# A change to a kernel

A Trainium2 kernel in raw Bass. Each change is traced through the code before it is run; then its result is given, and at the end why.

## The inputs

From the reference program:

~~~python
D_MODEL = 2048
BATCH = 1
SEQ = 256
DEPTH = 2
N_A_LAYERS = DEPTH // 2
N_B_LAYERS = DEPTH - N_A_LAYERS
SSM_WIDTH = D_MODEL // 2
SSM_GROUP = 16
SSM_GROUPS = SSM_WIDTH // SSM_GROUP
SSM_STATE = 64
DT_MIN = 0.001
DT_MAX = 0.1
N_HEADS = 16
HEAD_DIM = 128
N_KV_HEADS = 4
HEADS_PER_KV = N_HEADS // N_KV_HEADS
ATTN_WIDTH = N_HEADS * HEAD_DIM
KV_WIDTH = N_KV_HEADS * HEAD_DIM
N_BRANCH = 3
CMP_BLOCK = 32
CMP_STRIDE = 16
SEL_BLOCK = 64
N_SELECT = 16
WINDOW = 512
Q_BLOCK = 64
B_IN_WIDTH = ATTN_WIDTH * (1 + N_BRANCH) + N_BRANCH * N_HEADS
LN_EPS = 1e-5
DEEPNORM_ALPHA = (2 * DEPTH) ** 0.25
DEEPNORM_BETA = (8 * DEPTH) ** -0.25
MASK_VALUE = -1e30
FORCE_SCORE = 1e6
DEPTH_2 = 1
DIFF_WIDTH = D_MODEL // 2
SB_WIDTH = D_MODEL - DIFF_WIDTH
DIFF_QK_DIM = 64
DIFF_V_DIM = 2 * DIFF_QK_DIM
DIFF_HEADS = DIFF_WIDTH // DIFF_V_DIM
SB_HEAD_DIM = 128
SB_HEADS = SB_WIDTH // SB_HEAD_DIM
D_FF = 4 * D_MODEL
ROPE_THETA = 500000.0
ROPE_FRACTION_DEN = 4
BLOCK_Q = 128
def setup_inputs(seed=0):
    out = dict(first_inputs(seed))
    for name, value in second_inputs(seed + 1).items():
        if name != "x":
            out[name + "_2"] = value
    return out
def setup_inputs(seed=0):
    import zlib
    import numpy as np
    out = dict(_drawn_inputs(seed))
    spreads = {}
    factors = {'a_lam_re': 64.0,
     'a_b_re': 3.596,
     'a_b_im': 3.661,
     'a_c_re': 3.674,
     'a_c_im': 3.496,
     'a_b_glu': 38.178,
     'cmp_pos_k': 61.542,
     'cmp_pos_v': 8.0,
     'lambda_q1_2': 8.0,
     'lambda_k1_2': 8.0}
    for name, (base, spread) in spreads.items():
        noise = np.random.default_rng([zlib.crc32(name.encode()), seed]).standard_normal(out[name].shape)
        drawn = base * np.exp(spread * noise) if base else spread * noise
        out[name] = jnp.asarray(drawn.astype(out[name].dtype))
    for name, factor in factors.items():
        out[name] = (out[name] * factor).astype(out[name].dtype)
    return out
~~~

## The kernel

This version passes the check below. Parts that the changes do not touch are left out, as marked.

~~~python
import math
import numpy as np
import concourse.bass as bass
from concourse import mybir
F32 = mybir.dt.float32
F32R = mybir.dt.float32r
ALU = mybir.AluOpType
ACT = mybir.ActivationFunctionType
AX_X = mybir.AxisListType.X
P = 128
TOK = 256
NT = TOK // P
DM = 2048
KT = DM // P
COLS = 512
SLOTS = 8
# ... lines 17 to 20 left out
NST = 32
PH, NB = 4, TOK // 4
QST = NST // 4
HEADS, KVH, HD = 16, 4, 128
NCMP, CSTRIDE, CBLOCK = 15, 16, 32
# ... lines 26 to 33 left out
PI_B = float(np.float32(TWO_PI - PI_A - (TWO_PI - PI_A) % (2.0 ** -20)))
PI_C = float(np.float32(TWO_PI - PI_A - PI_B))
# ... lines 36 to 41 left out
U_BOUT, U_QKV, U_WOUT, U_MLP = 30, 34, 46, 50
G_AIN, G_GLU, G_AOUT, G_KV, G_NSA = 0, 4, 6, 10, 16
G_BOUT, G_QKV, G_WOUT, G_MLP = 32, 36, 48, 52
N_UNITS = 82
LAST_ROOT, LAST_TILE = 6, 3
OUT_ORDER = ([(c, k) for c in range(2) for k in range(6)] + [(c, k) for k in (6, 7) for c in range(2)]
             + [(c, k) for c in (2, 3) for k in range(SLOTS)])
OUT_DONE = [15, 16, 24, 32]
# ... lines 50 to 55 stand in the diff
        self.eng, self.sem, self.base, self.n = eng, sem, 0, 0
    def inc(self, ins):
        ins.then_inc(self.sem, 1)
        self.n += 1
        return self.base + self.n
    def wait(self, value=None):
        self.eng.wait_ge(self.sem, self.base + self.n if value is None else value)
    def link(self, ins):
        self.inc(ins)
# ... lines 65 to 71 stand in the diff
CONST_W = _at
CONST_FIRST = P + 16
def constants():
    c = np.zeros((P, CONST_W), np.float32)
    def put(name, value):
        at, width = _CONST[name]
        c[:, at:at + width] = value.reshape(P, width)
    row, col = np.arange(P)[:, None], np.arange(P)[None, :]
    put("ident", (row == col).astype(np.float32))
    diagonal = np.where(col <= row, 0.0, NEG).astype(np.float32)
    put("causal", np.concatenate([diagonal, np.zeros((P, P), np.float32), diagonal], axis=1))
# ... lines 83 to 101 stand in the diff
    n = np.arange(16)[None, None, :]
    valid = (n * CSTRIDE + CBLOCK - 1 <= t) & (n < NCMP)
    put("cmp_valid", valid.astype(np.float32))
    put("cmp_bias", np.where(valid, 0.0, NEG).astype(np.float32))
    put("steps", np.broadcast_to(PH * np.concatenate([np.arange(8), 8 * np.arange(8)]).astype(np.float32), (P, 16)))
    return c
def build(nc, ins, out):
# ... lines 109 to 112 left out
    def at(name, shape, dt, offset):
        return nc.alloc_sbuf_tensor_at(name, shape, dt, offset=offset)
    def sem(name):
        return ctx.enter_context(nc.semaphore(name))
    K1 = 1024
    RAW = at("raw", [P, SLOTS, 2, COLS], F32, base)
    WHL = at("w_high_low", [P, 2, SPLIT, 2, COLS], F32R, base + 32 * K1)
    WH, WL = (WHL[:, part, :, :, :] for part in range(2))
    XX = at("x_high_low", [P, KT, 2, TOK], F32R, base + 64 * K1)
    XH, XL = (XX[:, :, part, :] for part in range(2))
    X = at("x_rows", [P, NT, DM], F32, base + 96 * K1)
    HH = at("h_high", [P, KT, TOK], F32R, base + 112 * K1)
    HL = at("h_low", [P, KT, TOK], F32R, base + 128 * K1)
    placed = {}
    def region(start, limit):
        place = [start]
        def take(name, shape, dt=F32):
            size = int(np.prod(shape[1:])) * 4
            t = at(name, shape, dt, base + place[0])
            placed[name] = base + place[0]
# ... lines 133 to 136 left out
    END = 207 * K1 + 500
# ... lines 138 to 140 left out
    PT = small("param_cols", [P, 2, P])
    TMP = small("transposed_tmp", [P, 2, 2, TOK])
    def const(name):
        a, w = _CONST[name]
        return CST[:, a:a + w]
# ... lines 146 to 156 left out
    HNC = small("head_gains", [P, 2])
# ... lines 158 to 165 left out
    KD = ssm("tap_blocks", [P, 2, 3, P])
# ... lines 167 to 172 left out
    UP = [at(f"u_phases{i}", [P, QST, NB], F32, placed["y_cols"] + (4 + 2 * i) * K1) for i in range(2)]
# ... lines 174 to 196 left out
    KVC = at("kv_cmp", [P, 2, 2, CSTRIDE, TOK // CSTRIDE, 2, KVH], F32R, base + 112 * K1)
# ... lines 198 to 214 left out
    GT = at("gate_cols", [P, TOK], F32, placed["probs"])
    GW = at("gate_w", [P, KT, GATES], F32, base + kv_end)
    GWS = [at("gate_w_high", [P, KT, GATES], F32R, base + kv_end + 3 * K1),
           at("gate_w_low", [P, KT, GATES], F32R, base + kv_end + 6 * K1)]
    HN = at("normed_rows", [P, NT, DM], F32, base + 173 * K1)
    GB2 = at("gain_bias", [P, 2, DM], F32, base + 181 * K1)
    SQR = at("row_squares_out", [P, COLS], F32, base + 203 * K1)
    att = region(157 * K1, END)
    DQ = att("diff_q_cols", [P, 4, TOK])
    DK = att("diff_k_halves", [P, 2, 4, TOK])
    DV = att("diff_v_rows", [P, NT, COLS])
    SQ = att("sb_q_cols", [P, 4, TOK])
    SK = att("sb_k_cols", [P, 4, TOK])
    SV = att("sb_v_rows", [P, NT, COLS])
    P1 = att("probs_first", [P, 2, 384])
# ... lines 230 to 242 stand in the diff
    SUM = mlp("hidden_sums", [P, 2, COLS])
    HID = mlp("hidden_tmp", [P, 2, COLS])
    GF = mlp("last_gain", [P, DM])
    ACC = [ctx.enter_context(nc.psum_tensor(f"acc{i}", [P, NT, COLS], F32)) for i in range(2)]
    BANKS = [ctx.enter_context(nc.psum_tensor(f"banks{i}", [P, 2, COLS], F32)) for i in range(2)]
    BK = [BANKS[i // 2][:, i % 2, :] for i in range(4)]
    PAIRS = ACC + BANKS
# ... lines 250 to 252 left out
    slot_used = sem("slot_used")
    acc_free = sem("acc_free")
# ... lines 255 to 281 left out
    kv_added, kv_high, comp_turned = sem("kv_added"), sem("kv_high"), sem("comp_turned")
    comp_full, comp_act, comp_dve = sem("comp_full"), sem("comp_act"), sem("comp_dve")
    gate_split, gate_full, gate_tanh = sem("gate_split"), sem("gate_full"), sem("gate_tanh")
    gw_in = sem("gw_in")
# ... lines 286 to 292 stand in the diff
    sb_full, sb_summed = sem("sb_full"), sem("sb_summed")
    f_dve, f_pool = sem("f_dve"), sem("f_pool")
    sb_abs, sb_act = sem("sb_abs"), sem("sb_act")
    x_rows = sem("x_rows")
# ... lines 297 to 300 left out
    root_diag, root_cols, root_tables = sem("root_diag"), sem("root_cols"), sem("root_tables")
# ... lines 302 to 326 left out
    def _(sp):
        def slot(unit, s, src, view=None):
            if isinstance(unit, int) and unit == U_AIN + 1:
                sp.wait_ge(slot_used, s + 1)
            elif not isinstance(unit, int) or unit > 0:
                sp.wait_ge(lo_ready, unit * SLOTS - SLOTS + s + 1)
            dst = RAW[:, s, :, :] if view is None else view
            sp.dma_start(dst, src).then_inc(raw_in[s], 16)
# ... lines 335 to 355 left out
        def u_phases(q):
            sp.wait_ge(acc_free, q // 2 + 1)
# ... lines 358 to 361 left out
            for k in range(PH):
                for s4 in range(4):
                    dst = UP[q % 2].rearrange("p (b s) n -> p b s n", b=2)[32 * k:32 * k + 32, :, s4, :]
                    sp.dma_start(dst, UT[32 * s4:32 * s4 + 32, 2 * q:2 * q + 2, PH - 1 - k, :]).then_inc(u_in[q - 1], 16)
# ... lines 366 to 376 left out
        sp.wait_ge(slot_used, SLOTS * (U_GLU + 1))
# ... lines 378 to 396 left out
        for n in range(12):
            half, kind = divmod(n, 6)
# ... lines 399 to 412 left out
    def _(pe):
        def tick(tau, s, mode, pair, kt, start, stop, xh, xl):
# ... lines 415 to 429 left out
            ins_.then_inc(slot_used, 1)
        def gemm(unit, group, mode, xh=XH, xl=XL, ready=None, extras=None, s0=0, s1=SLOTS, kt0=0, parity=None):
            g2 = group if parity is None else parity
            if group >= 2:
                pe.wait_ge(acc_free, group - 1)
# ... lines 435 to 440 left out
        def tiles_apart(unit, pair, kt0, start, xh, xl):
            for t in range(NT):
                for s in range(SPLIT, SLOTS):
# ... lines 444 to 451 left out
                    if t:
                        ins_.then_inc(slot_used, 1)
                if t == 0:
                    ins_.then_inc(tile_full, 1)
        def tile_turn(first, n, rows=0):
            t, b = divmod(n, 4)
            if t:
                pe.wait_ge(tr_tmp, first + PORTIONS.index((0, 4 * b, 4)) + 1)
# ... lines 460 to 463 left out
        def keep_busy(group, n):
            pe.wait_ge(acc_free, group - 1)
# ... lines 466 to 489 left out
        def whole_tick(s):
# ... lines 491 to 498 left out
            ins_.then_inc(slot_used, 1)
        pe.wait_ge(const_in, 16)
        x_turn(0)
        def params_turn(n):
# ... lines 503 to 506 left out
            nc.tensor.transpose(ACC[1][:, n, 0:P], PR[:, 1 - n, :], ID).then_inc(params_full, 1)
# ... lines 508 to 532 left out
        def u_turn():
            bank = ring(u_fill())
            pe.wait_ge(acc_free, 1)
# ... lines 536 to 642 left out
        for n, (c, k) in enumerate(GLU_ORDER):
            if k == 0:
                pe.wait_ge(acc_free, G_GLU + c - 1)
# ... lines 646 to 652 left out
        pe.wait_ge(acc_free, G_AOUT + 2)
# ... lines 654 to 666 left out
        for kv_ in range(2):
            for s4 in range(4):
                s = 4 * kv_ + s4
                pe.wait_ge(lo_ready, (U_KV + 3) * SLOTS + s + 1)
                for i8 in range(8):
                    i = 8 * s4 + i8
                    half, i16 = divmod(i, CSTRIDE)
# ... lines 674 to 676 left out
                ins_.then_inc(slot_used, 1)
# ... lines 678 to 723 left out
        def group(g, more):
            def scores(n):
                if n == 0:
                    pe.wait_ge(acc_free, g * 4 + (G_NSA + 1))
# ... lines 728 to 736 left out
                else:
                    h, keys = (n - 2) % 4, KS if n < 6 else KW
                    nc.tensor.matmul(bank[:, 0:3 * P], ID_R[:, :], CAUSAL_R[:, :], start=True, stop=False, skip_group_check=True)
                    for t in range(NT):
                        lo, w = (0, P) if t == 0 else (P, TOK)
# ... lines 742 to 784 left out
        for g in range(4):
            group(g, g < 3)
# ... lines 787 to 790 left out
        pe.wait_ge(acc_free, G_BOUT + 2)
# ... lines 792 to 794 left out
        for n in range(6):
            if n == 4:
                keep_busy(G_QKV, 7)
            tile_turn(TR_H, n, 8)
        keep_busy(G_QKV, 4)
        def root_columns():
            pe.wait_ge(root_diag, 1)
# ... lines 802 to 819 stand in the diff
            if n == 4:
                pe.wait_ge(f_dve, 8)
            for m in range(2):
                nc.tensor.matmul(BK[m][:, 0:3 * P], ID_R[:, :], CAUSAL_R[:, :], start=True, stop=False, skip_group_check=True)
                for t in range(NT):
                    lo, w = (0, P) if t == 0 else (P, TOK)
                    ins_ = nc.tensor.matmul(BK[m][:, lo:lo + w], DQ[:, h, t * P:(t + 1) * P], DK[:, m, h, 0:w],
                                            start=False, stop=t == NT - 1, skip_group_check=True)
                ins_.then_inc(a_full, 1)
# ... lines 829 to 856 left out
        def sb_scores(n):
            h = n % 4
            if h == 0:
                pe.wait_ge(acc_free, G_QKV + 6 * (n // 4) + 6)
# ... lines 861 to 865 left out
        def sb_sums(n):
# ... lines 867 to 870 left out
            nc.tensor.matmul(BK[1][:, 0:384], const("later"), c, start=True, stop=False, skip_group_check=True)
            nc.tensor.matmul(BK[1][:, P:TOK], const("ones"), c[:, TOK:384], start=False, stop=True,
# ... lines 873 to 893 left out
                    if i == 4 * h + (12 if j else 9):
                        head_turn(order, 4 * j + 4)
        for n in range(12):
            j, kind = divmod(n, 6)
# ... lines 898 to 905 stand in the diff
                    second_stage("diff", j, 8 * (kind - 3) + s)
                elif j:
                    second_stage("sb", j - 1, 8 * kind + s)
            gemm(U_QKV + n, G_QKV + n, "rows" if kind in (2, 5) else "cols",
                 ready=tiles_ready(TR_H) if n == 0 else None, extras=beside)
        def residual_turns(chunk):
            pe.wait_ge(acc_free, G_WOUT + chunk + 1)
# ... lines 913 to 922 left out
        for n, (c, k) in enumerate(OUT_ORDER):
            if k == 0:
                pe.wait_ge(acc_free, G_WOUT + c - 1)
# ... lines 926 to 934 left out
        def wide(unit, free, pairs, ready=None, extras=None):
            for s in range(SLOTS):
# ... lines 937 to 940 left out
                for m in range(4):
                    if s == 0 and m % 2 == 0:
                        pe.wait_ge(acc_free, free[m // 2])
# ... lines 944 to 950 left out
                ins_.then_inc(slot_used, 1)
                if extras is not None:
                    extras(s)
        def quarter(q, first, last):
# ... lines 955 to 959 left out
            for j in range(4):
                pe.wait_ge(acc_free, g0 + (3 if j < 2 else 4))
# ... lines 962 to 972 left out
    def _(act):
        seen = [SLOTS]
        def high(base_, n=1):
            for _ in range(n):
# ... lines 977 to 980 left out
                if not isinstance(base_, int) or base_ + p >= SPLIT:
                    act.wait_ge(slot_used, base_ + (p - SPLIT + 1))
                first_one = isinstance(base_, int) and base_ + p == SLOTS
                nc.scalar.activation(WH[:, s % SPLIT, :, :], RAW[:, s, :, :], ACT.Copy).then_inc(hi_ready, SLOTS + 1 if first_one else 1)
# ... lines 985 to 991 left out
        def done(ticks, base_=0):
            act.wait_ge(slot_used, base_ + ticks)
        def squares(c):
# ... lines 995 to 1002 left out
        for dst, src in rows:
            act.dma_start(dst, src).then_inc(ssm_in, 16)
        def params_copy(n, i):
            act.wait_ge(params_full, n)
            nc.scalar.activation(PT[:, i, :], ACC[1][:, n - 1, 0:P], ACT.Copy).then_inc(params_done, 1)
# ... lines 1008 to 1015 left out
        def rounded(i0, i1):
            for i in range(i0, i1):
                act.wait_ge(tr_tmp, TR_X + i + 1)
                nc.scalar.activation(XH[:, 2 * i:2 * i + 2, :], XF[i // 4][:, 2 * i % 8:2 * i % 8 + 2, :], ACT.Copy).then_inc(xh_ready, 1)
# ... lines 1020 to 1057 left out
        def b_copy(q):
            for n in range(4):
# ... lines 1060 to 1062 left out
                nc.scalar.activation(BT[:, 2 * n:2 * n + 2, :, :].rearrange("p s r n -> p (s r n)"), bank[:, :], ACT.Copy).then_inc(ring_read, 1)
        def u_turned():
            bank = filled(u_fill())
            nc.scalar.activation(UP[0][:, :, :].rearrange("p s n -> p (s n)"), bank[:, :], ACT.Copy).then_inc(ring_read, 1)
        def bu_copy(q):
            if q:
                act.wait_ge(inputs_read, q)
            for ri in range(2):
                bank = filled(bu_fill(q, ri))
                nc.scalar.activation(BU[:, ri, :, :].rearrange("p s n -> p (s n)"), bank[:, :], ACT.Copy).then_inc(ring_read, 1)
        def taps_copy(q):
# ... lines 1074 to 1078 left out
            for s4 in range(4):
                h = slice(32 * s4, 32 * s4 + 32)
                dst = KD.rearrange("p b d c -> p (b d) c")[h, :, 32 * s4:32 * s4 + 32]
# ... lines 1082 to 1089 left out
        def decay(q):
            if q >= 2:
                act.wait_ge(scanned, q - 1)
            nc.scalar.activation(DECAY[:, q % 2, :, 1:NB], SP[:, 6, 8 * q:8 * q + 8].unsqueeze(2).to_broadcast([P, QST, NB - 1]),
                                 ACT.Copy).then_inc(decay_ready, 1)
        def u_copy(au):
# ... lines 1096 to 1101 left out
            ins_.then_inc(acc_free, 1)
        def z_epilogue(zu):
            for b in range(2):
                if b == 0:
                    done(SLOTS * (zu + 3))
                nc.scalar.activation(ZT[:, 4 * zu + 2 * b:4 * zu + 2 * b + 2, :].rearrange("p m t -> p (m t)"),
                                     ACC[zu][:, b, :], ACT.Tanh, scale=0.5).then_inc(act_part, 1)
# ... lines 1109 to 1111 left out
        def beside(tau):
# ... lines 1113 to 1119 left out
            if tau == 1:
                act.wait_ge(tab_dve, 1)
                nc.scalar.activation(SP[:, 1, :], SP[:, 3, :], ACT.Exp)
                nc.scalar.activation(SP[:, 6, :], SP[:, 3, :], ACT.Exp, scale=float(PH)).then_inc(tab_act, 1)
            if tau == 2:
                act.wait_ge(tab_dve, 2)
                nc.scalar.activation(SP[:, 4:6, :], SP[:, 4:6, :], ACT.Sin, scale=SINK).then_inc(tab_act, 1)
# ... lines 1127 to 1140 left out
            if tau == 5:
                act.wait_ge(tab_dve, 3)
                nc.scalar.activation(BASE[:, :, :, :], BASE[:, :, :, :], ACT.Sin, scale=SINK).then_inc(tab_act, 1)
# ... lines 1144 to 1211 left out
        for c in range(2):
# ... lines 1213 to 1215 left out
            for m in range(4):
# ... lines 1217 to 1219 left out
                nc.scalar.activation(ACC[c][:, m // 2, (m % 2) * TOK:(m % 2 + 1) * TOK], ACC[c][:, m // 2, (m % 2) * TOK:(m % 2 + 1) * TOK],
                                     ACT.Tanh, scale=0.5, bias=bias).then_inc(act_part, 1)
# ... lines 1222 to 1224 left out
        def tile_turned(first, m, row, gain, bias):
# ... lines 1226 to 1229 left out
            for kt in range(k0, k0 + width):
                j = kt - k0
                ins_ = nc.scalar.activation(TMP[:, m % 2, :, :].rearrange("p j t -> p (j t)")[:, j * P:(j + 1) * P],
                                            BK[k0 // 4][:, kt % 4 * P:(kt % 4 + 1) * P], ACT.Identity,
                                            scale=PT[:, row, gain + kt:gain + kt + 1], bias=PT[:, row, bias + kt:bias + kt + 1])
# ... lines 1235 to 1239 left out
        def half_copy(unit_, group, dst, scale=1.0):
            done(SLOTS * (unit_ + 1))
            nc.scalar.activation(dst, ACC[group % 2][:, 0, :], ACT.Copy, scale=scale).then_inc(act_part, 1)
        def flat(x):
            return x.rearrange("p m t -> p (m t)")
        def kvc_high(n):
            for k in range(4):
                b, half = divmod(k, 2)
                if k < 3:
                    act.wait_ge(kv_added, 3 * n + k + 1)
                else:
                    act.wait_ge(acc_free, G_KV + n + 1)
                nc.scalar.activation(KVC[:, n, half, :, :, 0, 2 * b:2 * b + 2].rearrange("p i n h -> p h n i"),
                                     KVS[:, 4 * n + k, :].rearrange("p (h n i) -> p h n i", h=2, i=CSTRIDE), ACT.Copy).then_inc(kv_high, 1)
# ... lines 1254 to 1257 left out
        def comp_rows():
            done(SLOTS * (U_KV + 4))
            for kv_ in range(2):
                nc.scalar.activation(KVS[0:8 * NCMP, 8 + kv_, 0:2 * P], BK[kv_][0:8 * NCMP, 0:2 * P], ACT.Copy).then_inc(comp_act, 1)
# ... lines 1262 to 1273 left out
        nc.scalar.activation(GT[0:GATES, :], BK[3][0:GATES, 0:TOK], ACT.Tanh, scale=0.5).then_inc(gate_tanh, 1)
        def rows_copy(g):
            for i in range(2):
# ... lines 1277 to 1279 left out
                nc.scalar.activation(TMP[:, i, :, :], BK[i].rearrange("p (j t) -> p j t", j=2)[:, :, :], ACT.Copy).then_inc(tr_tmp, 1)
        def group(g, more, base_):
            def probs(n):
# ... lines 1283 to 1288 left out
                for t in range(NT):
                    lo, w = (0, P) if t == 0 else (P, TOK)
# ... lines 1291 to 1293 left out
            def turned_probs(n):
# ... lines 1295 to 1297 left out
                if n < 2:
                    nc.scalar.activation(PTC[0:16, n, :], BK[2][0:16, :], ACT.Copy).then_inc(pt_ready, 1)
                else:
                    nc.scalar.activation(PTB[:, n % 2, :], BK[2][:, 0:384], ACT.Copy).then_inc(pt_ready, 1)
            def z_tanh_(j):
                act.wait_ge(slot_used, g * 32 + SLOTS * (U_NSA + 2 + j))
                if j:
                    act.wait_ge(z_used, g * 3 + j)
                for t in range(NT):
                    nc.scalar.activation(ZB[:, t, :], ACC[(1 + j) % 2][:, t, :], ACT.Tanh, scale=0.5).then_inc(z_tanh, 1)
# ... lines 1308 to 1321 left out
        def q_epilogue(g):
            act.wait_ge(slot_used, g * 32 + SLOTS * (U_NSA + 5))
            nc.scalar.activation(flat(QT[:, 0:2, :]), ACC[0][:, 0, :], ACT.Copy, scale=HD ** -0.5).then_inc(act_part, 1)
        done(SLOTS * (U_NSA + 1))
        nc.scalar.activation(flat(QT[:, 0:2, :]), ACC[0][:, 0, :], ACT.Copy, scale=HD ** -0.5).then_inc(act_part, 1)
        first_tick = SLOTS * (U_NSA + 1)
        assert seen[0] == first_tick + LEAD, (seen[0], first_tick)
        with act.Fori(0, 3) as g:
            seen[0] = LEAD
            group(g, True, g * 32 + first_tick)
        seen[0] = first_tick + 96 + LEAD
        group(3, False, 0)
# ... lines 1334 to 1348 left out
            nc.scalar.activation(LSM[:, 0:2], LSM[:, 0:2], ACT.Exp).then_inc(lam_act, 1)
        def raw_epilogue(n):
            unit_ = U_QKV + [0, 1, 6, 7][n]
            dst = (DQ, KR)[n % 2]
# ... lines 1353 to 1361 stand in the diff
                raw_epilogue(2 * j + kind)
                return
            if kind in (3, 4):
                return
            dst = {2: DV[:, 0, :], 5: SV[:, 0, :]}[kind]
# ... lines 1367 to 1370 left out
            half_copy(U_QKV + n, G_QKV + n, dst, RSTD[:, 0:1])
# ... lines 1372 to 1377 left out
        def head_copy(kind, order):
            act.wait_ge(tr_full, TR_MIX + order + 1)
            act.wait_ge(split_done, TR_MIX + order - 1)
            nc.scalar.activation(TMP[:, order % 2, 0, :], BK[2 if kind else 3][:, 0:TOK], ACT.Identity, bias=0.0,
                                 scale=HNC[:, kind:kind + 1]).then_inc(tr_tmp, 1)
        def second_stage(kind, j, i):
            for h in range(4):
                n = 4 * j + h
                order = 8 * j + (0 if kind == "diff" else 4) + h
                if kind == "diff":
                    if i == 4 * h:
                        for m in range(2):
                            dst = (P1, P2)[m]
# ... lines 1391 to 1393 left out
                            for t in range(NT):
                                lo, w = (0, P) if t == 0 else (P, TOK)
                                ins_ = nc.scalar.activation(dst[:, n % 2, lo:lo + w], BK[m][:, lo:lo + w], ACT.Exp,
# ... lines 1397 to 1399 left out
                    if i == 4 * h + 2:
# ... lines 1401 to 1403 left out
                        nc.scalar.activation(PT2[:, n % 2, :], BK[2][:, 0:384], ACT.Copy).then_inc(b_act, 1)
# ... lines 1405 to 1422 left out
        for n in range(12):
            j, kind = divmod(n, 6)
            def beside(s, n=n, j=j, kind=kind):
                if n < 2 and SQUARED[8 * n + s] is not None:
# ... lines 1427 to 1432 stand in the diff
                    second_stage("sb", j - 1, 8 * kind + s)
            unit(first=(lambda n=n: qkv_epilogue(n - 1)) if n else None, extras=beside, ticks=SLOTS if n else SLOTS - 3)
        for n in range(12):
            high(0)
# ... lines 1437 to 1440 left out
        def gained(chunk):
            for i in (2 * chunk, 2 * chunk + 1):
                act.wait_ge(tr_full, TR_H2 + i + 1)
                for j in range(2):
                    kt = 2 * i + j
                    ins_ = nc.scalar.activation(XH[:, kt, :], BK[i % 4][:, j * TOK:(j + 1) * TOK], ACT.Copy,
                                                scale=PT[:, 0, 48 + kt:49 + kt])
                ins_.then_inc(tr_tmp, 1)
        def last_chunk(s):
            if s == 0:
                gained(3)
            if s == 1:
                squares(3)
        high(0)
        second_stage("sb", 1, 24)
        for ticks, chunks in ((7, (0, 1)), (8, (2,)), (4, ())):
# ... lines 1457 to 1459 left out
            for c in chunks:
                act.wait_ge(acc_free, G_WOUT + c + 1)
                squares(c)
        def halves(j, b):
            return PAIRS[b if j % 2 == 0 else 2 + b].rearrange("p m (c t) -> p m c t", c=2)
        def hidden(q, j):
            act.wait_ge(slot_used, q * 64 + SLOTS * (U_MLP + j + 1))
            for b in range(2):
                if j:
                    act.wait_ge(hid_dve, q * 8 + (2 * j - 1 + b))
                nc.scalar.activation(SUM[:, b, :].rearrange("p (m t) -> p m t", m=2), halves(j, b)[:, :, 1, :], ACT.Copy).then_inc(hid_part, 1)
            for b in range(2):
                act.wait_ge(hid_dve, q * 8 + (2 * j + b + 1))
                kt = 4 * j + 2 * b
                nc.scalar.activation(flat(HH[:, kt:kt + 2, :]), HID[:, b, :], ACT.Copy).then_inc(hid_high, 1)
        def quarter(q, base_, last, extras=None):
            for j in range(8):
# ... lines 1477 to 1479 left out
                if last and j >= 5:
                    act.wait_ge(acc_free, G_MLP + 24 + j)
# ... lines 1482 to 1490 left out
        def last_tile(t):
# ... lines 1492 to 1495 left out
            nc.scalar.activation(X[:, t, 0:DM // 2], X[:, t, 0:DM // 2], ACT.Copy, scale=RSTD[:, t:t + 1]).then_inc(last_scaled, 1)
# ... lines 1497 to 1501 left out
    def _(v):
        steps = Steps(v, dve_steps)
        seen = [SLOTS]
        V = nc.vector
# ... lines 1506 to 1520 left out
        def flat(x):
            return x.rearrange("p m t -> p (m t)")
# ... lines 1523 to 1543 left out
        V.tensor_copy(PR[64:96, 1, :].rearrange("s (w p) -> s w p", w=2), LDT[64:96, :].unsqueeze(2).to_broadcast([32, 2, 64])).then_inc(rows_set, 1)
# ... lines 1545 to 1573 left out
        def base_products():
            wide = [P, NST, 16]
# ... lines 1576 to 1599 left out
        def complex_times(out, a, b, n):
            wide = [P, n, 2, NST]
# ... lines 1602 to 1609 left out
        def b_powers(q, ri):
            st = slice(8 * q, 8 * q + 8)
            wide = [P, PH, QST, 16]
# ... lines 1613 to 1628 left out
        def c_powers(q, ri):
            st = slice(8 * q, 8 * q + 8)
            wide = [P, 3, QST, 16]
# ... lines 1632 to 1646 left out
        def rotations(q, i):
            wide = [P, QST, 8, 8]
# ... lines 1649 to 1776 left out
                steps.inc(V.tensor_copy(CAUSAL_R[:, :], const("causal")))
                steps.inc(V.tensor_copy(ID_R[:, :], const("ident")))
# ... lines 1779 to 1813 left out
        def residual(unit_done, pair, chunk, alpha=None):
# ... lines 1815 to 1856 left out
        def layer_norm(order, group, unit_, first):
# ... lines 1858 to 1863 left out
            v.wait_ge(slot_used, SLOTS * unit_)
# ... lines 1865 to 1882 left out
        def half_copy(unit_, group, dst, scale=1.0):
            part()
            v.wait_ge(slot_used, SLOTS * (unit_ + 1))
            ins_ = V.tensor_scalar(dst, ACC[group % 2][:, 1, :], scale, None, ALU.mult, ALU.bypass)
            ins_.then_inc(acc_free, 1)
        def kv_pieces(x):
            return x.rearrange("p (h n i) -> p h n i", h=2, i=CSTRIDE)
        def kvc_add(n):
            pos = (PT[:, 0, 80:112], PT[:, 1, 96:128])[n]
            v.wait_ge(slot_used, SLOTS * (U_KV + n + 1))
            for k in range(4):
                b, half = divmod(k, 2)
                shift = pos[:, CSTRIDE * half:CSTRIDE * (half + 1)].unsqueeze(1).unsqueeze(1).to_broadcast([P, 2, TOK // CSTRIDE, CSTRIDE])
                V.tensor_tensor(kv_pieces(KVS[:, 4 * n + k, :]), kv_pieces(ACC[(G_KV + n) % 2][:, b, :]), shift,
                                ALU.add).then_inc(kv_added if k < 3 else acc_free, 1)
        def kvc_low(n, k):
            b, half = divmod(k, 2)
# ... lines 1900 to 1902 left out
            else:
                v.wait_ge(acc_free, G_KV + n + 1)
# ... lines 1905 to 1948 left out
        def group(g, more, base_):
            def maxima(n):
                v.wait_ge(s_full, g * 10 + (n + 1))
                if n < 2:
# ... lines 1953 to 1956 left out
                    V.tensor_tensor(c, c, NM[:, n, 0:4].unsqueeze(2).to_broadcast([P, 4, 16]), ALU.subtract).then_inc(nm_ready, 1)
                    return
                for t in range(NT):
                    lo, w = (0, P) if t == 0 else (P, TOK)
# ... lines 1961 to 1988 left out
            def z_epilogue(j):
                v.wait_ge(o_read, g * 10 + (2, 6, 10)[j])
                for t in range(NT):
# ... lines 1992 to 1994 left out
                    if t:
                        ins_.then_inc(acc_free, 1)
                        v.wait_ge(acc_free, g * 4 + (G_NSA + 2 + j))
# ... lines 1998 to 2025 left out
        def q_epilogue(g, share):
            v.wait_ge(act_part, share)
            v.wait_ge(slot_used, g * 32 + SLOTS * (U_NSA + 5))
            V.tensor_scalar(flat(QT[:, 2:4, :]), ACC[0][:, 1, :], HD ** -0.5, None, ALU.mult, ALU.bypass).then_inc(acc_free, 1)
# ... lines 2030 to 2064 left out
        def root_diagonals():
            v.wait_ge(rstd_rows, 5)
            for t in range(NT):
                ins_ = V.tensor_scalar(RD[:, t, :], ID, RSTD[:, t:t + 1], None, ALU.mult, ALU.bypass)
# ... lines 2069 to 2072 left out
        def rotary_tables():
            v.wait_ge(root_cols, 1)
            steps.link(V.tensor_copy(RR[:, :], BK[3][:, 0:TOK]))
            for name in ("cos", "sin"):
                steps.inc(V.tensor_tensor(const(name), const(name), RR[:, :], ALU.mult))
# ... lines 2078 to 2082 left out
        def lambdas():
            v.wait_ge(lam_act, 1)
            steps.link(V.tensor_tensor(LSM[:, 2:3], LSM[:, 1:2], LSM[:, 0:1], ALU.subtract))
            steps.inc(V.tensor_scalar(LSM[:, 3:4], LSM[:, 2:3], -LAM_INIT, None, ALU.add, ALU.bypass))
# ... lines 2087 to 2117 stand in the diff
                return
            v.wait_ge(slot_used, SLOTS * (U_QKV + n + 1))
            if j and kind == 3:
                v.wait_ge(c_full, 8)
            for b in range(2):
                dst = (SQ if kind == 3 else SK)[:, 2 * b:2 * b + 2, :]
                ins_ = V.scalar_tensor_tensor(dst, ACC[(G_QKV + n) % 2][:, b, :].rearrange("p (m t) -> p m t", m=2),
                                              HD ** -0.5 if kind == 3 else 1.0, RR[:, :].unsqueeze(1).to_broadcast([P, 2, TOK]),
                                              ALU.mult, ALU.mult)
                if b:
                    ins_.then_inc(acc_free, 1)
# ... lines 2129 to 2134 left out
        def normed(order):
            v.wait_ge(r_pool, order + 1)
            for t in range(NT):
                ins_ = V.tensor_scalar(ON[:, order % 2, t, :], BK[3][:, t * P:(t + 1) * P],
                                       SM[:, order % 2, 20 + t:21 + t], None, ALU.mult, ALU.bypass)
# ... lines 2140 to 2143 left out
        def head_split(order, kt):
            v.wait_ge(tr_tmp, TR_MIX + order + 1)
            split(HH[:, kt, :], HL[:, kt, :], TMP[:, order % 2, 0, :])
        def diagonal(x):
            return x.rearrange("p (b q) -> p b q", b=3)[:, 0:3:2, :]
        def second_stage(kind, j, i):
            for h in range(4):
# ... lines 2151 to 2153 left out
                if kind == "diff":
                    if i == 4 * h:
                        for m in range(2):
                            v.wait_ge(a_full, 2 * n + m + 1)
                            for t in range(NT):
                                lo, w = (0, P) if t == 0 else (P, TOK)
# ... lines 2160 to 2167 left out
                        for t in range(NT):
                            lo, w = (0, P) if t == 0 else (P, TOK)
# ... lines 2170 to 2182 left out
                else:
                    if j and i == 4 * h + 8:
                        mean_square(order)
                    if i == 4 * h:
# ... lines 2187 to 2189 left out
                        steps.link(V.tensor_scalar(b, s_, 0.0, None, ALU.min, ALU.bypass))
# ... lines 2191 to 2196 left out
                        V.tensor_tensor(diagonal(c), diagonal(c), const("strict").unsqueeze(1).to_broadcast([P, 2, P]),
# ... lines 2198 to 2208 left out
        for n in range(12):
            j, kind = divmod(n, 6)
            def beside(s, n=n, j=j, kind=kind):
                if n < 2 and NATURAL[8 * n + s] is not None:
                    natural(NATURAL[8 * n + s])
# ... lines 2214 to 2230 stand in the diff
                    second_stage("sb", j - 1, 8 * kind + s)
            unit(first=(lambda n=n: qkv_epilogue(n - 1)) if n else None, extras=beside, ticks=SLOTS if n else SLOTS - 3)
        for n in range(12):
            low(0)
# ... lines 2235 to 2267 left out
        def hidden(q, j):
            for b in range(2):
# ... lines 2270 to 2273 left out
                if b:
                    ins_.then_inc(acc_free, 1)
                else:
                    steps.inc(ins_)
            for b in range(2):
                if b:
                    v.wait_ge(acc_free, q * 8 + (G_MLP + j + 1))
# ... lines 2281 to 2286 left out
            for b in range(2):
                kt = 4 * j + 2 * b
                v.wait_ge(hid_high, q * 8 + (2 * j + b + 1))
                V.tensor_tensor(flat(HL[:, kt:kt + 2, :]), HID[:, b, :], f32(flat(HH[:, kt:kt + 2, :])), ALU.subtract).then_inc(h_ready, 1)
# ... lines 2291 to 2320 left out
        def last_tile(t):
            xr = X[:, t, 3 * COLS:]
            if t:
                v.wait_ge(slot_used, SLOTS * (U_MLP + 32))
# ... lines 2325 to 2339 left out
    def _(pool):
        GP = nc.gpsimd
        steps = Steps(pool, pool_steps)
# ... lines 2343 to 2350 left out
        for dst, src in rows:
            pool.dma_start(dst, src).then_inc(params_in, 16)
# ... lines 2353 to 2370 left out
        for half in range(2):
# ... lines 2372 to 2380 left out
            pool.wait_ge(gain_in, 32 * (half + 1))
            if half == 0:
                steps.n = 1
            for n in range(4):
                t, part_ = n % 2, slice(n // 2 * COLS, (n // 2 + 1) * COLS)
                xr = X[:, t, half * DM // 2 + n // 2 * COLS:half * DM // 2 + (n // 2 + 1) * COLS]
                pool.wait_ge(slot_used, U_KV * SLOTS + 3 + 16 * half + 4 * n)
                steps.link(GP.tensor_tensor(xr, xr, GB[:, 0, part_], ALU.mult))
                pool.wait_ge(slot_used, U_KV * SLOTS + 5 + 16 * half + 4 * n)
# ... lines 2390 to 2402 left out
        for m in range(2):
            GP.memset(DK[64 - 64 * m:128 - 64 * m, m, :, :], 0.0).then_inc(zeroed, 1)
# ... lines 2405 to 2414 left out
        def second_stage(kind, j, i):
            for h in range(4):
# ... lines 2417 to 2421 left out
                else:
                    if j and i == 4 * h + 8:
                        head_rsqrt(order)
                    if i == 4 * h + 5:
                        pool.wait_ge(sb_act, 3 * n + 3)
                        d = SA[:, n % 2, :].rearrange("p (b q) -> p b q", b=3)[:, 0:3:2, :]
                        GP.tensor_tensor(d, d, const("strict").unsqueeze(1).to_broadcast([P, 2, P]), ALU.mult).then_inc(f_pool, 1)
# ... lines 2429 to 2458 left out
~~~

## The check

Each version is built for the chip and then run in the instruction-level simulator with its race detector on. The run must end, and the outputs must be finite and agree with the reference within bounds. A version can fail by a data race, a semaphore race, a deadlock, NaN or inf, wrong values, a read of memory that it has not written, or a refusal by the build. The simulator fills memory that was never written with NaN and refuses most reads of bytes that still belong to an earlier tile.

## Change 1, to the kernel above

~~~diff
--- before.py
+++ after.py
@@ -50,6 +50,8 @@
 GLU_ORDER = [(0, 0), (0, 1), (0, 2), (1, 0), (1, 1), (0, 3), (1, 2), (1, 3)]
 NATURAL = [0, 1, 2, 3, 4, None, None, None, 5, 6, 7] + [None] * 5
 SQUARED = [None, 0, 1, 2, 3, None, None, None, 4, 5, 6, 7] + [None] * 4
+PARTNERS_AT = [(1, 7), (2, 3), (7, 1), (8, 1)]
+ROTARY_AT = [(2, 1), (2, 5), (7, 4), (8, 4)]
 PORTIONS = [(0, 0, 4), (0, 4, 4), (1, 0, 2), (1, 2, 2), (1, 4, 4), (0, 8, 4), (1, 8, 4), (0, 12, 4), (1, 12, 4)]
 class Steps:
     def __init__(self, eng, sem):
@@ -65,7 +67,7 @@
         self.wait()
 _CONST = {}
 _at = 0
-for _name, _width in [("ident", P), ("steps", 16), ("causal", 3 * P), ("rotate", P), ("strict", P), ("later", P), ("ones", P),
+for _name, _width in [("ident", P), ("steps", 16), ("causal", 3 * P), ("strict", P), ("later", P), ("ones", P),
                       ("cos", TOK), ("sin", TOK), ("cmp_bias", NT * 16), ("cmp_valid", NT * 16)]:
     _CONST[_name] = (_at, _width)
     _at += _width
@@ -83,19 +85,13 @@
     put("strict", (row < col).astype(np.float32))
     put("later", (row > col).astype(np.float32))
     put("ones", np.ones((P, P), np.float32))
-    rot = np.zeros((P, P), np.float32)
     inv_freq = (np.float32(500000.0) ** (-np.arange(0, 16, 2, dtype=np.float32) / np.float32(16))).astype(np.float32)
     cos, sin = np.ones((P, TOK), np.float32), np.zeros((P, TOK), np.float32)
     pos = np.arange(TOK, dtype=np.float32)
     for d in range(P):
-        if d % 64 < 8:
-            rot[d + 8, d] = -1.0
-        elif d % 64 < 16:
-            rot[d - 8, d] = 1.0
         if d % 64 < 16:
             angle = pos * inv_freq[d % 8]
-            cos[d], sin[d] = np.cos(angle), np.sin(angle)
-    put("rotate", rot)
+            cos[d], sin[d] = np.cos(angle), np.sin(angle) * (1 if d % 64 >= 8 else -1)
     put("cos", cos)
     put("sin", sin)
     t = np.arange(NT)[None, :, None] * P + np.arange(P)[:, None, None]
@@ -230,13 +226,14 @@
     P2 = att("probs_second", [P, 2, 384])
     PT2 = att("mixed_cols", [P, 2, 384])
     SA, SB, SC = (at(f"stick_{x}", [P, 2, 384], F32, placed[y]) for x, y in zip("abc", ("probs_first", "probs_second", "mixed_cols")))
-    RT = att("rotary_tmp", [P, 2, TOK])
+    RT0 = att("rotary_tmp", [P, 2, TOK])
     ON = att("head_rows", [P, 2, NT, HD])
     JUNK = att("squares", [P, NT, HD])
     SM = att("head_small", [P, 2, 24])
     RR = att("root_columns", [P, TOK])
     KR = att("diff_k_cols", [P, 4, TOK])
-    RD = at("root_diagonals", [P, NT, P], F32, placed["rotary_tmp"])
+    RT = [RT0, TMP[:, :, 1, :]]
+    RD = at("root_diagonals", [P, NT, P], F32, placed["squares"])
     LAM4 = at("lambda_rows", [P, 4, 64], F32, base + 206 * K1)
     LSM = at("lambda_small", [P, 8], F32, base + 207 * K1)
     mlp = region(157 * K1, END)
@@ -286,7 +283,7 @@
     s_full, nm_ready, p_ready = sem("s_full"), sem("nm_ready"), sem("p_ready")
     t_full, pt_ready, o_full, o_read = sem("t_full"), sem("pt_ready"), sem("o_full"), sem("o_read")
     z_tanh, z_used = sem("z_tanh"), sem("z_used")
-    rot_raw, rot_full = sem("rot_raw"), sem("rot_full")
+    rot_raw, partners_in, rot_used = sem("rot_raw"), sem("partners_in"), sem("rot_used")
     a_full, b_full, c_full = sem("a_full"), sem("b_full"), sem("c_full")
     a_dve, a_act, w_dve = sem("a_dve"), sem("a_act"), sem("w_dve")
     b_act, ss_act, ms_dve, r_pool, on_dve = sem("b_act"), sem("ss_act"), sem("ms_dve"), sem("r_pool"), sem("on_dve")
@@ -802,18 +799,11 @@
             for t_ in range(NT):
                 ins_ = nc.tensor.matmul(BK[3][:, t_ * P:(t_ + 1) * P], const("ones"), RD[:, t_, :], start=True, stop=True)
             ins_.then_inc(root_cols, 1)
-        def rotate(n):
-            pair = [G_QKV, G_QKV + 1, G_QKV + 6, G_QKV + 7][n] % 2
-            dst = (DQ, KR)[n % 2]
-            for b in range(2):
-                pe.wait_ge(rot_raw, 2 * n + b + 1)
-                ins_ = nc.tensor.matmul(ACC[pair][:, b, :], const("rotate"),
-                                        dst[:, 2 * b:2 * b + 2, :].rearrange("p m t -> p (m t)"), start=True, stop=True)
-                ins_.then_inc(rot_full, 1)
         def diff_scores(n):
             h = n % 4
             if h == 0:
                 pe.wait_ge(acc_free, G_QKV + 6 * (n // 4) + 3)
+                pe.wait_ge(rot_used, 2 * (n // 4) + 2)
                 pe.wait_ge(zeroed, 7)
             if n:
                 pe.wait_ge(a_act, 2 * n)
@@ -898,8 +888,6 @@
             def beside(s, n=n, j=j, kind=kind):
                 if n == 0 and s in (1, 3):
                     tile_turn(TR_H, 6 + s // 2, 8)
-                if s == 1 and kind in (1, 2):
-                    rotate(2 * j + kind - 1)
                 if n == 1 and s == 5:
                     root_columns()
                 if kind >= 3:
@@ -1353,9 +1341,22 @@
             done(SLOTS * (unit_ + 1))
             if n >= 2:
                 act.wait_ge(a_full, 8)
+                act.wait_ge(rot_used, n - 1)
+            nc.scalar.activation(flat(dst[:, 0:2, :]), ACC[n % 2][:, 0, :], ACT.Copy,
+                                 scale=64 ** -0.5 if n % 2 == 0 else 1.0).then_inc(rot_raw, 1)
+        def partners(n):
+            dst = (DQ, KR)[n % 2]
+            if n == 0:
+                act.wait_ge(root_cols, 1)
+            else:
+                act.wait_ge(rot_used, n)
+            act.wait_ge(rot_raw, n + 1)
+            act.wait_ge(acc_free, [G_QKV, G_QKV + 1, G_QKV + 6, G_QKV + 7][n] + 1)
             for b in range(2):
-                nc.scalar.activation(flat(dst[:, 2 * b:2 * b + 2, :]), ACC[n % 2][:, b, :], ACT.Copy,
-                                     scale=64 ** -0.5 if n % 2 == 0 else 1.0).then_inc(rot_raw, 1)
+                for lo in (0, 64):
+                    for a in range(2):
+                        act.dma_start(RT[b][lo + 8 * a:lo + 8 * a + 8, :, :],
+                                      dst[lo + 8 - 8 * a:lo + 16 - 8 * a, 2 * b:2 * b + 2, :]).then_inc(partners_in, 16)
         def qkv_epilogue(n):
             j, kind = divmod(n, 6)
             if kind < 2:
@@ -1427,6 +1428,8 @@
                     row_square(SQUARED[8 * n + s])
                 if n == 2 and s == 2:
                     lambda_powers()
+                if (n, s) in PARTNERS_AT:
+                    partners(PARTNERS_AT.index((n, s)))
                 if kind >= 3:
                     second_stage("diff", j, 8 * (kind - 3) + s)
                 elif j:
@@ -2087,31 +2090,40 @@
             v.wait_ge(hn_in, 32)
             steps.link(V.tensor_scalar(HNC[:, 0:1], HNC[:, 0:1], 1.0 - LAM_INIT, None, ALU.mult, ALU.bypass))
         def rotary(n):
-            group = [G_QKV, G_QKV + 1, G_QKV + 6, G_QKV + 7][n]
             dst = (DQ, KR)[n % 2]
+            v.wait_ge(partners_in, 128 * (n + 1))
             for b in range(2):
-                v.wait_ge(rot_full, 2 * n + b + 1)
                 d = dst[:, 2 * b:2 * b + 2, :]
                 wide = [P, 2, TOK]
-                ins_ = V.tensor_tensor(RT[:, :, :], ACC[group % 2][:, b, :].rearrange("p (m t) -> p m t", m=2),
-                                       const("sin").unsqueeze(1).to_broadcast(wide), ALU.mult)
+                ins_ = V.tensor_tensor(RT[b][:, :, :], RT[b][:, :, :], const("sin").unsqueeze(1).to_broadcast(wide), ALU.mult)
                 steps.inc(ins_)
                 steps.link(V.tensor_tensor(d, d, const("cos").unsqueeze(1).to_broadcast(wide), ALU.mult))
                 if n % 2:
                     for m in range(2):
                         half = slice(64 * m, 64 * m + 64)
-                        ins_ = V.tensor_tensor(DK[half, m, 2 * b:2 * b + 2, :], d[half, :, :], RT[half, :, :], ALU.add)
+                        ins_ = V.tensor_tensor(DK[half, m, 2 * b:2 * b + 2, :], d[half, :, :], RT[b][half, :, :], ALU.add)
                         if m == 0:
                             steps.inc(ins_)
                 else:
-                    ins_ = V.tensor_tensor(d, d, RT[:, :, :], ALU.add)
+                    ins_ = V.tensor_tensor(d, d, RT[b][:, :, :], ALU.add)
                 if b:
-                    ins_.then_inc(acc_free, 1)
+                    ins_.then_inc(rot_used, 1)
+                    v.wait_ge(rot_used, n + 1)
                 else:
                     steps.link(ins_)
+        def raw_epilogue(n):
+            dst = (DQ, KR)[n % 2]
+            v.wait_ge(slot_used, SLOTS * (U_QKV + [0, 1, 6, 7][n] + 1))
+            v.wait_ge(rot_raw, n + 1)
+            if n >= 2:
+                v.wait_ge(a_full, 8)
+                v.wait_ge(rot_used, n - 1)
+            V.tensor_scalar(flat(dst[:, 2:4, :]), ACC[n % 2][:, 1, :], 64 ** -0.5 if n % 2 == 0 else 1.0, None,
+                            ALU.mult, ALU.bypass).then_inc(acc_free, 1)
         def qkv_epilogue(n):
             j, kind = divmod(n, 6)
             if kind < 2:
+                raw_epilogue(2 * j + kind)
                 return
             if kind in (2, 5):
                 half_copy(U_QKV + n, G_QKV + n, (DV if kind == 2 else SV)[:, 1, :], RSTD[:, 1:2])
@@ -2214,17 +2226,17 @@
                 if n == 1:
                     if s == 3:
                         root()
+                        steps.inc(V.memset(RT0[:, :, :], 0.0))
                     if s == 4:
                         root_diagonals()
                     if s == 5:
                         rotary_tables()
-                        rotary(0)
                 if n == 2 and s == 0:
                     lambda_sums()
                 if n == 2 and s == 4:
                     lambdas()
-                if s == 1 and (n == 7 or kind == 2):
-                    rotary(2 * j + kind - 1)
+                if (n, s) in ROTARY_AT:
+                    rotary(ROTARY_AT.index((n, s)))
                 if kind >= 3:
                     second_stage("diff", j, 8 * (kind - 3) + s)
                 elif j:
~~~

### Trace

1. The hunks, in order.
- `PARTNERS_AT`, `ROTARY_AT`: (unit, tick) positions.
- The constant "rotate" is removed; the sign moves into `sin`.
- `RT` becomes `[RT0, TMP[:, :, 1, :]]`; `RD` moves onto `placed["squares"]`.
- `rot_full` is replaced by `partners_in` and `rot_used`.
- PE: `rotate` and its call are removed; `diff_scores` waits on `rot_used`.
- ACT: `raw_epilogue` copies only bank 0; `partners` issues 8 DMAs into `RT[b]`.
- DVE: `rotary` reads `RT[b]` in place; a new `raw_epilogue` copies bank 1 and takes over the `acc_free` increment; a memset of `RT0` at (1,3); `rotary` calls move.

2. Values. The old matmul gave out[d] = -x[d+8] for d%64<8 and x[d-8] for 8≤d%64<16. The DMA with a=0 writes partitions lo..lo+8 from lo+8..lo+16; a=1 writes lo+8..lo+16 from lo..lo+8. The sin table is negated for d%64<8. The product is the same. Both DMA sides are [8, 2, 256] fp32 with partitions in dim 0, and no cast is needed on the ACT queue.

3. Rows the DMAs do not write: 16..63 and 80..127 of `RT[b]`. `rotary` multiplies all 128 partitions by `sin`, which is 0 there, so those rows must be written and finite. `RT0` gets the memset at (1,3). `RT[1]` is `TMP[:, m, 1, :]`, flat columns 256..511. `tile_turned` writes `[:, j*P:(j+1)*P]` for j below `width`; `PORTIONS` has width 4, which covers 0..511. `rows_copy` writes all of `TMP[:, i, :, :]` for i=0,1 under the same name. These rows hold finite data.

4. Is the memset ordered before the DMAs into `RT0`? DVE order is memset (1,3), then `root_diagonals` (1,4) → `root_diag` → PE `root_columns` → `root_cols` → `partners(0)` waits `root_cols >= 1`. The memset's completion goes to `dve_steps` through `steps.inc`, with no wait on the printed lines. The end of `root_diagonals` and the per-tick code are left out, so whether a steps wait lies between cannot be read here. The memset precedes the `root_diag` signaller on the DVE queue, which the Trainium skill ("PSUM — Partial Sum Buffer") calls strict FIFO. With those lines left out, this stays a possible race.

5. `TMP` halves. The `TR_H` turns end at unit 0 (s=1,3), and the gemm for n=0 waits `tiles_ready(TR_H)`. `partners(0)` waits `acc_free >= G_QKV+1`, which follows that gemm. `head_copy` and `head_split` touch only `TMP[:, order%2, 0, :]`, disjoint from index 1. No overlap with the DMAs is seen.

6. `RD` on `JUNK` bytes: both are [P, 2, 128] fp32, 1 KiB. It is written by `root_diagonals` under the name `RD`, then read by PE. `JUNK` as squares output belongs to the later head stages; those lines are left out.

7. `acc_free` counts. DVE `raw_epilogue` runs as `first` of the next unit and increments once per group, replacing the increment in `rotary`. It waits `rot_raw >= n+1`, so ACT's bank-0 read is complete before the pair is freed. The order stays group 0, 1, 2, ...; `gemm` waits `group-1`. In `diff_scores`, `G_QKV+3` still means that V is copied. `rot_raw` now increments once per n, matching every `n+1` wait.

8. `rot_used`, by trips.
- n=0: `partners(0)` on ACT at (1,7); `rotary(0)` on DVE at (2,1) waits `partners_in >= 128` (8×16), then sets `rot_used` = 1.
- n=1: `partners(1)` at (2,3) waits `rot_used >= 1`, `rot_raw >= 2`, `acc_free >= G_QKV+2` (DVE `first` of unit 2). `rotary(1)` at (2,5) waits 256 and sets 2.
- `diff_scores(0)` waits 2; `diff_scores(4)` waits 4.
- n=2: the epilogues at the start of unit 7 wait `a_full >= 8` and `rot_used >= 1`; `partners(2)` at (7,1) waits 2 and `acc_free >= G_QKV+7`; `rotary(2)` at (7,4).
- n=3: the epilogues wait `rot_used >= 2` before overwriting `KR`; `partners(3)` at (8,1) waits 3, `G_QKV+8`; `rotary(3)` at (8,4) waits 512.
Each wait is met by an earlier position, or by DVE's `first` of the same unit. No cycle appears. For n odd only the m=1 add carries `rot_used`; the m=0 add gets `steps.inc`, as with `acc_free` before.

9. Is `partners_in` ambiguous? The Trainium skill ("DMA: Bandwidth & Descriptors") warns that DMAs in flight on one semaphore can fill each other's count. The wait is for the whole batch, 128(n+1), and batch n+1 is issued only after `rot_used >= n+1`, which follows that wait. Only the full batch reaches the value.

10. Do the DMAs read complete sources? `dst[:, 0:2]` is ACT's own write, covered by `rot_raw >= n+1`; `dst[:, 2:4]` is DVE's, covered by the `acc_free` wait. `rotary`'s in-place write `d*cos` follows the `partners_in` wait, so the DMA reads are finished.

11. Removed waits. `rotary(0)` used to follow `rotary_tables` directly; it now runs four ticks later on the same queue, so the scaled `cos`/`sin` are no closer than before. The DK writes in `rotary(3)` versus PE reads: DVE has waited `a_full >= 8`. In DVE `raw_epilogue` n=2, `DQ` overwrite is covered by the same wait. The Pool memset of the other DK halves is untouched bytes.

12. PSUM. ACT reads bank 0 and DVE bank 1 of `ACC[n%2]`, after ACT in any case. The group is G_QKV+{0,1,6,7} with G_QKV=36, parity 0,1,0,1 = n%2. `rotary_tables` reads `BK[3]` as before. The new `tensor_tensor` inputs: `RT[b]`, `sin` start at partition 0; `d[half]`, `RT[b][half]` start together. `CONST_FIRST = P + 16` precedes the removed entry.

13. Stale rows over trips: in-place multiplication sets the unwritten rows of `RT[1]` to finite×0 = 0 after n=0. Between n=1 and n=2 nothing printed writes those bytes. `gained` writes `XH`, not `TMP`. No later user of `TMP` index 1 is printed.

14. Weighing. Values, counts and shapes agree, and no deadlock was found. The riskiest new access is the first DMA batch into `RT0` against the DVE memset, ordered by `act.wait_ge(root_cols, 1)` through `root_diag`, whose completion link lies partly in unprinted lines. Next is the reuse of `TMP` index 1, closed by the `acc_free` wait in `partners`. No fault certain on the printed lines; the forecast is a pass, with a data race as the leading alternative.

Verdict before the run: it passes the check (chance of passing: 60 in 100).

### Result

The version passed the check. It also gave the right result on a Trainium2 chip.

## Why change 1 passed

A near version read memory that it had not written, or went out of bounds:

~~~text
RuntimeError: Attempt to read data for sbuf tensor rotary_tmp_142 (id: 99) accessed memory that's potentially conflicting with
  - gain_bias_128 (line 110, 
~~~

From that version to this one:

~~~diff
--- before.py
+++ after.py
@@ -234,5 +234,5 @@
     KR = att("diff_k_cols", [P, 4, TOK])
     RT = [RT0, TMP[:, :, 1, :]]
-    RD = at("root_diagonals", [P, NT, P], F32, placed["rotary_tmp"])
+    RD = at("root_diagonals", [P, NT, P], F32, placed["squares"])
     LAM4 = at("lambda_rows", [P, 4, 64], F32, base + 206 * K1)
     LSM = at("lambda_small", [P, 8], F32, base + 207 * K1)
@@ -2227,4 +2227,5 @@
                     if s == 3:
                         root()
+                        steps.inc(V.memset(RT0[:, :, :], 0.0))
                     if s == 4:
                         root_diagonals()
~~~

The weakest place is `RT0`. `partners` writes only partitions 0..15 and 64..79 of `RT[b]`, while `rotary` reads all 128 in `V.tensor_tensor(RT[b][:, :, :], RT[b][:, :, :], const("sin")...)`. The old code filled all of `RT` from PSUM first; the new code does not.

The line that keeps it right is `steps.inc(V.memset(RT0[:, :, :], 0.0))`. Without it, partitions 16..63 and 80..127 of `rotary_tmp` were never written under that name. The near version's message names `rotary_tmp_142` as read and `gain_bias_128` as the first conflicting tensor, where the printed text is cut off; it does not print the instruction, likely the `sin` multiply for b=0.

The addresses agree: `att` starts at 157 KiB, and 4+8+4+4+4+4+3+3+3 = 37 puts `rotary_tmp` at 194 to 196 KiB if the left-out lines of `take` add no padding, inside `gain_bias` (181 to 197 KiB).

The deciding rule is the check's: most reads of bytes that still belong to an earlier tile are refused, this `tensor_tensor` read among them, even when the factor is 0.

`RD` had to move as well: `root_diagonals` writes at s == 4, after the memset at s == 3, and on `placed["rotary_tmp"]` it would likely take 1 KiB back under another name (not run separately). `RT[1]` needs no memset because `rows_copy` writes all of `TMP[:, i, :, :]`. On the chip, finite stale values times 0 would likely do no harm (not run).

The trace in hindsight. Step 3 decided it: it listed the partitions the DMAs leave unwritten and closed them with the memset and the `TMP` writers. Step 6 checked the new place of `RD` but did not see why it moved: it would have overlaid `RT0` after the memset. Step 14 ranked the memset-against-DMA race first, not the stale read that the near version shows. Steps 4, 5, 6 and 13 rested partly on left-out lines. The pass settles, for the simulator's race detector, the doubt of step 4 and the reuse of `TMP` index 1; the correct chip run agrees with that but does not prove the ordering.

To carry over. When a PSUM result that filled a whole scratch tile is replaced by DMAs into some partitions only, check that the remaining partitions are written under the tile's own name before a full-width read, and that no alias placed on those bytes is written in between.
